# A change to a kernel

A Trainium2 kernel in raw Bass. Each change is traced through the code before it is run; then its result is given, and at the end why.

## The inputs

From the reference program:

~~~python
D_MODEL = 1024
BATCH = 1
SEQ = 512
DEPTH = 2
DEC_BATCH = 8
DEC_SEQ = 4
PAST_LEN = 4096
PAGE_SIZE = 128
CHUNK = 128
A_HEADS = 4
D_A = D_MODEL // 2
A_HEAD_DIM = D_A // A_HEADS
POOL_WINDOWS = (2, 4, 8, 16)
B_GROUPS = len(POOL_WINDOWS)
D_B = D_MODEL // 2
B_GROUP_DIM = D_B // B_GROUPS
POOL_HIST = max(POOL_WINDOWS) - 1
D_C = D_MODEL // 2
CONV_C = 31
D_D = D_MODEL // 2
CONV_D = 3
N_MEM = 256
MEM_HEADS = 4
MEM_HEAD_DIM = D_MODEL // MEM_HEADS
N_GROUPS = 4
EXPERTS_PER_GROUP = 4
N_EXPERTS = N_GROUPS * EXPERTS_PER_GROUP
TOP_K_INNER = 2
D_EXPERT = 512
DN_ALPHA = (2 * DEPTH) ** 0.25
DN_BETA = (8 * DEPTH) ** -0.25
N_EVEN = (DEPTH + 1) // 2
N_ODD = DEPTH // 2
LN_EPS = 1e-5
kernel_name = 'hybrid_gmlp_pool_conformer_shortconv_hmoe_step'
~~~

The reference program's inputs, by name, type and shape:

~~~text
x_prompt: float32 [1, 512, 1024]
x_sample: float32 [8, 4, 1024]
cache_mem_k: float32 [2, 8, 256, 4, 256]
cache_mem_v: float32 [2, 8, 256, 4, 256]
state_pool: float32 [1, 8, 15, 512]
state_conv_c: float32 [1, 8, 30, 512]
state_conv_d: float32 [1, 8, 2, 512]
mem_prompt: float32 [1, 256, 1024]
w_in_ab: float32 [1, 1024, 1536]
ln_v_g: float32 [1, 512]
ln_v_b: float32 [1, 512]
w_spatial: float32 [1, 4, 128, 128]
b_spatial: float32 [1, 4, 128]
w_pool: float32 [1, 4, 128, 128]
pool_scale: float32 [1, 512]
w_out_ab: float32 [1, 1024, 1024]
w_in_cd: float32 [1, 1024, 2560]
conv_c_w: float32 [1, 31, 512]
conv_c_b: float32 [1, 512]
ln_c_g: float32 [1, 512]
ln_c_b: float32 [1, 512]
conv_d_w: float32 [1, 3, 512]
w_out_cd: float32 [1, 1024, 1024]
w_q: float32 [2, 1024, 1024]
w_k: float32 [2, 1024, 1024]
w_v: float32 [2, 1024, 1024]
w_o: float32 [2, 1024, 1024]
w_group: float32 [2, 1024, 4]
b_group: float32 [2, 4]
w_router: float32 [2, 1024, 16]
b_router: float32 [2, 16]
w_gate: float32 [2, 16, 1024, 512]
w_up: float32 [2, 16, 1024, 512]
w_down: float32 [2, 16, 512, 1024]
ln_g: float32 [2, 3, 1024]
ln_b: float32 [2, 3, 1024]
~~~

## The kernel

This version passes the check below. Parts that the changes do not touch are left out, as marked.

~~~python
from contextlib import ExitStack
import concourse.bass as bass
from concourse import mybir
ALU = mybir.AluOpType
ACT = mybir.ActivationFunctionType
AX = mybir.AxisListType.X
F32 = mybir.dt.float32
F32R = mybir.dt.float32r
BF16 = mybir.dt.bfloat16
U32 = mybir.dt.uint32
I32 = mybir.dt.int32
P = 128
def trunk_kernel(nc, a, outs):
    D = a["x_prompt"].shape[2]
    SEQ = a["x_prompt"].shape[1]
    NB, TS = a["x_sample"].shape[0], a["x_sample"].shape[1]
# ... lines 17 to 19 left out
    EXPERTS, FF = a["w_gate"].shape[1], a["w_gate"].shape[3]
    GROUPS = a["w_group"].shape[2]
    PER = EXPERTS // GROUPS
    HIST = a["state_pool"].shape[2]
    HALF = D // 2
    TAPS_C, TAPS_D = a["conv_c_w"].shape[1], a["conv_d_w"].shape[1]
    HC, HDD = TAPS_C - 1, TAPS_D - 1
    KC = D // P
    G4 = HALF // P
    NS = NB * TS
    TOK = SEQ + NS
    TILES = SEQ // P + 1
    LASTT = TILES - 1
# ... lines 33 to 35 left out
    ALPHA = (2 * DEPTH) ** 0.25
    EPS = 1e-5
    QSCALE = HD ** -0.5
    SLOTS = P
    LEVELS = -(-TOK // SLOTS) - 1
    FURTHER = 2 * TOK // SLOTS
    RING = 4
# ... lines 43 to 63 left out
        kind = "spl" if dst_split else "plain"
# ... lines 65 to 127 left out
    def share(semaphore, stages):
        at = 0
# ... lines 130 to 157 left out
    with ExitStack() as ctx:
        def sb(name, shape, dt=F32):
            return ctx.enter_context(nc.sbuf_tensor(name, shape, dt))
        SIGS = {}
        def sig(name):
            name = SHARED.get(name, (name, 0))[0]
            if name not in SIGS:
                SIGS[name] = ctx.enter_context(nc.semaphore("s_" + name))
            return SIGS[name]
        def past(name):
            return SHARED.get(name, (name, 0))[1]
# ... lines 169 to 171 left out
        h = sb("h", [P, TILES, D])
        xhi = sb("xhi", [P, KC, TOK], F32R)
        xlo = sb("xlo", [P, KC, TOK], F32R)
        gb = sb("gb", [P, 2, D])
        ARENA = 11008
        arena = sb("arena", [P, ARENA])
        ident = sb("ident", [P, P])
# ... lines 179 to 189 stand in the diff
        pool_scale = sb("pool_scale", [P, G4])
        CROWS = TAPS_C + TAPS_D + 3
# ... lines 192 to 205 left out
        rt = sb("rt", [P, 8, TILES])
        rw = sb("rw", [P, TILES, 2])
        member = sb("member", [P, TILES, EXPERTS], BF16)
        rank = sb("rank", [P, TILES, EXPERTS])
# ... lines 210 to 221 stand in the diff
        mem_rows = area(0, 2048, "p (m n) -> p m n", m=MT)
        kv_rows = [area(4074 + 1024 * i, 1024) for i in range(2)]
        memT = area(2048, 2048, "p (k n) -> p k n", k=KC)
        kv2_rows = [area(4352 + 1024 * i, 1024) for i in range(2)]
        ZW, SW = HIST + SEQ, HIST + TS
        ZL = ZW + NB * SW
# ... lines 228 to 238 left out
        CW, CSW = HC + SEQ, HC + TS
        CL = CW + NB * CSW
# ... lines 241 to 245 left out
        DW, DSW = HDD + SEQ, HDD + TS
        DL = DW + NB * DSW
# ... lines 248 to 257 left out
        KT = [area(4352 + 2048 * i, 2048, "p (k m) -> p k m", k=KC) for i in range(2)]
# ... lines 259 to 262 left out
        xg = [area(1024 * i, 1024) for i in range(2)]
        silu = area(2048, 512)
        hid = area(2560, 512)
        both = area(5760, 2 * TILES * EXPERTS, "p (j t e) -> p j t e", j=2, t=TILES)
        ye = [area(3072 + 1024 * i, 1024) for i in range(2)]
        hit = [area(5120 + 320 * i, 320).bitcast(BF16).rearrange("p (t n) -> p t n", t=TILES) for i in range(2)]
        logitT = area(6400, 640, p=ROUTE)
        back = [[area(6400 + 2048 * i + 1024 * j, 1024) for j in range(2)] for i in range(2)]
        wr_rows = area(10496, KC * ROUTE, "p (k n) -> p k n", k=KC)
        xgT_hi = xhi[:, :, 0:P]
        xgT_lo = xlo[:, :, 0:P]
# ... lines 274 to 280 stand in the diff
        first_rank = area(10784, FURTHER)
# ... lines 282 to 284 left out
        own = area(10800, TILES * EXPERTS, "p (t e) -> p t e", t=TILES)
# ... lines 286 to 291 stand in the diff
        hidT = area(1024, 512, "p (k n) -> p k n", k=4)
# ... lines 293 to 296 left out
        A_, B_, C_, D_ = range(4)
# ... lines 298 to 300 left out
        def by_head(rows_of):
# ... lines 302 to 307 stand in the diff
            return pair_flat(i).rearrange("p (k n) -> p k n", k=KC)
        block = ctx.enter_context(nc.Block())
        def wait_release(eng, i, shift=0):
            if i >= RING:
                kind, value = ring_release[i - RING]
                eng.wait_ge(sig("lo_made" if kind == "spl" else "plain_used"), value + shift)
        def chained(eng, name):
            n = [0]
            def link(ins):
                n[0] += 1
                ins.then_inc(sig(name), 1)
                eng.wait_ge(sig(name), n[0])
            def mark(ins):
                n[0] += 1
                ins.then_inc(sig(name), 1)
                return n[0]
# ... lines 324 to 351 left out
        def again(l, name):
            return sig(f"again{l}_{name}")
# ... lines 354 to 356 left out
        def _(sp):
            sp.dma_start(mem_rows, a["mem_prompt"][0].rearrange("(m p) n -> p m n", p=P)).then_inc(sig("mem_landed"), 16)
            i_raw = 0
            for u in UNITS:
                if u[0] == "unit":
                    _, key, src, wait_kv = u
                    if wait_kv:
                        if key[1]:
                            sp.wait_ge(sig("tails_stored"), 16 * (1 + NB + 2 * MT))
                        else:
                            for par in range(2):
                                sp.wait_ge(sig(f"kv_stored{par}"), 16 * MT)
                    wait_release(sp, i_raw)
                    for dst, part in src(raw[i_raw % RING][:, :]):
                        sp.dma_start(dst, part).then_inc(sig(f"raw_landed{i_raw % RING}"), 16)
                    i_raw += 1
                    if key == ("wk0", 3):
                        sp.dma_start(h[:, 0:LASTT, :], a["x_prompt"][0].rearrange("(t p) n -> p t n", p=P)).then_inc(sig("x_landed"), 16)
# ... lines 375 to 382 stand in the diff
                    slot = (rb + k) % RING
                    if isinstance(e, int):
                        src = w[e]
                    else:
                        src = w[bass.ds(e, 1)].rearrange("a p k n -> (a p) k n")
                    sp.dma_start(raw[slot][:, :].rearrange("p (k n) -> p k n", k=src.shape[1]), src).then_inc(sig(f"raw_landed{slot}"), 16)
# ... lines 389 to 432 left out
        def _(pe):
# ... lines 434 to 458 left out
            def column_product(tag, name, u, o, pair):
# ... lines 460 to 463 left out
                for k in range(KC):
                    at = k * 256 + o * P
# ... lines 466 to 471 left out
            def half_columns(tag, name, half):
# ... lines 473 to 476 left out
                for o in range(2):
                    for k in range(KC):
                        at = k * 256 + o * P
# ... lines 480 to 495 left out
            def product_then_columns(tag, name, operands_ready, first_half, after_tile=None):
                for t in range(TILES + 1):
# ... lines 498 to 504 left out
                    if t == TILES:
                        pe.wait_ge(sig(tag + "_res"), past(tag + "_res") + TILES)
                        pe.wait_ge(sig(tag + "_hi"), past(tag + "_hi") + 3)
                        pe.wait_ge(sig(tag + "_lo"), past(tag + "_lo") + 3)
# ... lines 509 to 512 left out
            def small_operands():
                pe.wait_ge(sig("small_landed0"), 16 * N_SMALL[0])
                for g in range(G4):
                    mm = pe.transpose(ps[:, 4, g * P:(g + 1) * P], ws_rows[:, g, :], ident[:, :])
                mm.then_inc(sig("ws_tr"), 1)
# ... lines 518 to 524 stand in the diff
            pe.wait_ge(sig("mem_lo"), past("mem_lo") + MT)
            n = 0
# ... lines 527 to 741 left out
            def router(l):
# ... lines 743 to 749 left out
                pe.transpose(ps[0:1, 7, 0:1], ident[0:1, 0:1], ident[0:1, 0:1]).then_inc(again(l, "used"), 1)
                pe.wait_ge(sig(f"member{l}"), past(f"member{l}") + 1)
                for t in range(TILES + 1):
                    for tt in range(min(t + 1, TILES)):
                        mm = pe.matmul(ps[:, 3, t * EXPERTS:(t + 1) * EXPERTS], (before if tt == t else ones)[:, :], member[:, tt, :],
                                       start=(tt == 0), stop=(tt == min(t, LASTT)))
                mm.then_inc(sig(f"rank{l}_mm"), 1)
            def experts(l):
                sb_ = MOE_SPL[l]
                def find_tokens(c, i):
                    n = c + 2 * i
                    pe.wait_ge(sig(f"hit{l}"), past(f"hit{l}") + n + 1)
# ... lines 762 to 768 stand in the diff
                    pe.wait_ge(sig(f"gathered{c % 2}"), 16 * (l * EXPERTS // 2 + c // 2 + 1) + 16 * i)
# ... lines 770 to 776 stand in the diff
                        s = (sb_ + k0 + q) % RING
                        pe.wait_ge(sig("hi_made"), unit_value(sb_, k0 + q, i))
                        pe.wait_ge(sig("lo_made"), unit_value(sb_, k0 + q, i))
                        for kk in range(k_unit):
                            k = q * k_unit + kk
                            for n, (x, w) in enumerate(((hi, whi), (lo, whi), (hi, wlo))):
                                for half in range(nbanks):
                                    at = (kk * nbanks + half) * 512
# ... lines 785 to 787 left out
                def step(c, i):
                    n, k = c + 2 * i, first_unit(c)
                    if c < EXPERTS:
                        pe.wait_ge(sig(f"xg{l}_hi"), past(f"xg{l}_hi") + n + 1)
                        pe.wait_ge(sig(f"xg{l}_lo"), past(f"xg{l}_lo") + n + 1)
                        if c:
                            pe.wait_ge(sig(f"hid{l}"), past(f"hid{l}") + n)
                        expert_product(k, i, 0, xgT_hi, xgT_lo, 4, 1)
                        expert_product(k + 2, i, 1, xgT_hi, xgT_lo, 4, 1)
# ... lines 797 to 802 stand in the diff
                        if c > 1:
                            pe.wait_ge(sig(f"ye{l}"), past(f"ye{l}") + n - 1)
                        expert_product(k, i, 2, hidT_hi, hidT_lo, 2, 2)
                    if c < EXPERTS:
                        pe.wait_ge(sig(f"hid{l}"), past(f"hid{l}") + n + 1)
                        if c:
                            pe.wait_ge(sig(f"hid{l}_lo"), past(f"hid{l}_lo") + n)
# ... lines 810 to 817 stand in the diff
                gathered_columns(0, 0)
# ... lines 819 to 827 left out
            def further(l):
                pe.wait_ge(sig(f"ye{l}"), past(f"ye{l}") + EXPERTS)
                pe.wait_ge(sig(f"hid{l}_lo"), past(f"hid{l}_lo") + EXPERTS)
                pe.wait_ge(sig(f"tok{l}"), past(f"tok{l}") + EXPERTS)
                n = further_blocks(pe, l)
# ... lines 833 to 839 stand in the diff
                    mm.then_inc(again(l, "tr"), 1)
# ... lines 841 to 847 stand in the diff
                    for part in range(2):
                        for q in range(2):
                            pe.wait_ge(again(l, f"landed{q}"), 32 + 48 * i)
                            for kk in range(4):
                                mm = pe.matmul(ps[:, part, :], rowsT[:, 4 * q + kk, :], again_slot(l, 2 * part + q)[:, 512 * kk:512 * kk + 512],
                                               start=(q == 0 and kk == 0), stop=(q == 1 and kk == 3))
                            mm.then_inc(again(l, "used"), 1)
                    pe.wait_ge(again(l, "hid"), 1 + i)
# ... lines 856 to 859 left out
                    for q in range(2):
                        pe.wait_ge(again(l, f"landed{q}"), 48 + 48 * i)
                        for kk in range(2):
                            for half in range(2):
                                at = 1024 * kk + 512 * half
# ... lines 865 to 1002 left out
        def _(act):
# ... lines 1004 to 1150 left out
            def make_hi_moe(l, k, i):
                r, s = MOE_RAW[l] + k, MOE_SPL[l] + k
                act.wait_ge(sig(f"raw_landed{r % RING}"), LANDED[r] + 48 * i)
                act.wait_ge(sig("split_used"), s - RING + 1 + 12 * i)
                act.activation(whi[s % RING][:, :], raw[r % RING][:, :], ACT.Copy).then_inc(sig("hi_made"), 1)
# ... lines 1156 to 1168 left out
            def experts(l):
                def gathered_hi(c, i):
                    n = c + 2 * i
                    act.wait_ge(sig(f"xg{l}_tr"), past(f"xg{l}_tr") + n + 1)
                    act.activation(xgT_hi, pair_chunks(C_), ACT.Copy).then_inc(sig(f"xg{l}_hi"), 1)
                def step(c, i):
                    n, k = c + 2 * i, first_unit(c)
                    if c < EXPERTS:
                        own, nxt = ahead(c)
                        for kk in own:
                            make_hi_moe(l, kk, i)
                        act.wait_ge(sig("split_used"), unit_value(MOE_SPL[l], k + 1, i))
# ... lines 1181 to 1191 stand in the diff
                        par = (c - 1) % 2
                        act.wait_ge(sig("split_used"), unit_value(MOE_SPL[l], down, i))
                        if c > 2:
                            act.wait_ge(sig(f"y{par}_stored"), 16 * (l * EXPERTS // 2 + (c - 1) // 2) + 16 * i)
                        elif l:
                            act.wait_ge(sig(f"y{par}_stored"), 16 * l * EXPERTS // 2)
                        act.activation(ye[par], pair_flat(B_), ACT.Copy).then_inc(sig(f"ye{l}"), 1)
# ... lines 1199 to 1209 stand in the diff
                    step(c, 0)
                with act.Fori(0, EXPERTS // 2 - 3) as i:
# ... lines 1212 to 1216 left out
            def further(l):
                act.wait_ge(sig(f"hid{l}"), past(f"hid{l}") + EXPERTS)
# ... lines 1219 to 1230 left out
            def conv_small():
# ... lines 1232 to 1237 left out
                at = 0
# ... lines 1239 to 1326 left out
        def _(dve):
# ... lines 1328 to 1337 left out
            def statistics(tag, t, m, pieces):
                for n, piece in enumerate(pieces):
                    ins = dve.bn_stats(bn[0:m, n, :], piece)
# ... lines 1341 to 1357 left out
            for g in range(G4):
                ins = dve.tensor_copy(zT[:, g, ZW:ZL].rearrange("p (b s) -> p b s", b=NB)[:, :, 0:HIST],
# ... lines 1360 to 1368 left out
            def pool_group(g):
# ... lines 1370 to 1379 left out
                dve.scalar_tensor_tensor(pz[:, g, SEQ:TOK].rearrange("p (b s) -> p b s", b=NB), s_s, 1.0 / w, z_s, ALU.mult, ALU.subtract)
                link(dve.tensor_tensor(pz[:, g, 0:w - 1], cur[:, HIST:HIST + w - 1], inv_count[:, 0:w - 1], ALU.mult))
                dve.tensor_tensor(pz[:, g, 0:w - 1], pz[:, g, 0:w - 1], zT[:, g, HIST:HIST + w - 1], ALU.subtract).then_inc(sig("pooled"), 1)
            def pooled_lo():
                for g in range(G4):
                    bank = 2 * ((g + 1) % 2)
                    dve.wait_ge(sig("b_hi"), g + 1)
                    dve.scalar_tensor_tensor(xlo[:, G4 + g, 0:SEQ], ps[:, bank, :], pool_scale[:, g:g + 1],
# ... lines 1388 to 1394 stand in the diff
                    m = rows(t)
# ... lines 1396 to 1407 left out
                if t >= 1:
# ... lines 1409 to 1412 left out
                    for g in range(G4):
                        u = uv[tt % 2][0:m, g * P:(g + 1) * P]
                        ins = dve.scalar_tensor_tensor(u, ps[0:m, 4 + tt % 2, g * P:(g + 1) * P], bias[0:m, g:g + 1], u, ALU.add, ALU.mult)
# ... lines 1416 to 1424 left out
            def residual_norm(tag, t, psum_ready):
# ... lines 1426 to 1428 left out
                ins = dve.scalar_tensor_tensor(hv, hv, ALPHA, pair_flat((t + odd(tag)) % 2)[0:m, :], ALU.mult, ALU.add)
# ... lines 1430 to 1444 left out
            def key_copy(l, n):
                key = ("k", l) if n == 0 else ("ks", l, n - 1)
                dst = KT[n % 2]
# ... lines 1448 to 1513 left out
            def router(l):
# ... lines 1515 to 1538 left out
                for j in range(2):
                    ins = dve.tensor_tensor(both[:, j, :, :].rearrange("p t (g k) -> p t g k", g=GROUPS),
# ... lines 1541 to 1543 left out
                dve.tensor_tensor(rt[:, 4, :], rt[:, 3, :], rt[:, 2, :], ALU.subtract).then_inc(sig(f"expert{l}_shift"), 1)
                dve.wait_ge(sig(f"rank{l}_mm"), past(f"rank{l}_mm") + 1)
# ... lines 1546 to 1548 left out
                dve.tensor_scalar(rank[:, :, :], rank[:, :, :], -1.0, None, ALU.add).then_inc(sig(f"ranked{l}"), 1)
            def weights_and_slots(l):
                dve.wait_ge(sig(f"group{l}_exp"), past(f"group{l}_exp") + 1)
                dve.wait_ge(sig(f"expert{l}_exp"), past(f"expert{l}_exp") + 1)
                link(dve.tensor_reduce(rt[:, 1, :], group_exp, AX, ALU.add))
                dve.reciprocal(rt[:, 1, :], rt[:, 1, :])
                link(dve.tensor_scalar(rt[:, 6, :], rt[:, 5, :], 1.0, None, ALU.add))
                link(dve.reciprocal(rt[:, 6, :], rt[:, 6, :]))
                link(dve.tensor_tensor(rw[:, :, 0], rt[:, 6, :], rt[:, 1, :], ALU.mult))
                link(dve.tensor_tensor(rw[:, :, 1], rt[:, 5, :], rw[:, :, 0], ALU.mult))
                by_expert = [P, TILES, EXPERTS]
# ... lines 1560 to 1580 stand in the diff
                    n = c + 2 * i
# ... lines 1582 to 1589 stand in the diff
                    lo_of(xgT_lo, pair_chunks(C_), xgT_hi).then_inc(sig(f"xg{l}_lo"), 1)
# ... lines 1591 to 1612 stand in the diff
                hits(0, 0)
                hits(1, 0)
                tokens(0, 0)
                tokens(1, 0)
# ... lines 1617 to 1627 left out
            def list_blocks(l):
# ... lines 1629 to 1636 left out
                for n in range(4):
                    src, dst, d = total[n % 2], total[(n + 1) % 2], 2 ** n
# ... lines 1639 to 1649 left out
                link(dve.tensor_reduce(first_rank, nth, AX, ALU.add))
                link(dve.tensor_scalar(first_rank, first_rank, 1.0, float(SLOTS), ALU.add, ALU.mult))
                link(dve.tensor_tensor(nth, is_of, iota[:, 0:EXPERTS].unsqueeze(1).to_broadcast(table), ALU.mult))
                with nc.allow_low_precision(reason="whole numbers below 16"):
                    link(dve.tensor_reduce(block_expert[:, :], nth[0:1, :, :], AX, ALU.add))
# ... lines 1655 to 1661 stand in the diff
                    def step(ins):
                        done[0] += 1
                        ins.then_inc(again(l, "own"), 1)
                        dve.wait_ge(again(l, "own"), done[0] + 6 * i)
                    expert = is_of[:, bass.ds(i, 1), :].to_broadcast([P, TILES, EXPERTS])
                    step(dve.tensor_tensor(own, rank[:, :, :], expert, ALU.mult))
                    step(dve.tensor_reduce(own_rank, own, AX, ALU.add))
# ... lines 1669 to 1672 left out
                    dve.tensor_tensor(hit_f, iota[:, :].unsqueeze(1).to_broadcast(marks), own_rank.unsqueeze(2).to_broadcast(marks),
                                      ALU.is_equal).then_inc(again(l, "hit"), 1)
                    dve.wait_ge(again(l, "tok_mm"), 1 + i)
                    with nc.allow_low_precision(reason="whole numbers below 1024"):
                        dve.tensor_reduce(tok_of[0][:, :], ps[:, 7, 0:2], AX, ALU.add).then_inc(again(l, "tok"), 1)
# ... lines 1678 to 1686 left out
                    dve.tensor_tensor(hid, silu, ps[:, 1, :], ALU.mult).then_inc(again(l, "hid"), 1)
# ... lines 1688 to 1694 left out
                        dve.scalar_tensor_tensor(hv, pair_flat(t % 2)[0:m, :], own_gate[0:m, t:t + 1], hv, ALU.mult, ALU.add).then_inc(again(l, "added"), 1)
                    dve.wait_ge(again(l, "added"), 1 + TILES + TILES * i)
                    dve.tensor_copy(spare, own_rank[:, 0:1]).then_inc(again(l, "own"), 1)
# ... lines 1698 to 1851 left out
        def _(pool):
            link = chained(pool, "pool_chain")
            consts = sig("consts")
            link(pool.memset(ident[:, :], 0.0))
            pool.affine_select(out=ident[:, :], in_=ident[:, :], compare_op=ALU.not_equal, fill=1.0, base=0,
                               pattern=[[-1, P]], channel_multiplier=1).then_inc(consts, 1)
            link(pool.memset(before[:, :], 1.0))
            pool.affine_select(out=before[:, :], in_=before[:, :], compare_op=ALU.is_gt, fill=0.0, base=0,
# ... lines 1860 to 1868 stand in the diff
            link(pool.memset(valid[:, :], 1.0))
            pool.affine_select(out=valid[:, LASTT:TILES], in_=valid[:, LASTT:TILES], compare_op=ALU.is_ge, fill=0.0, base=NS - 1,
                               pattern=[[0, 1]], channel_multiplier=-1).then_inc(consts, 1)
            def load_gb(g, b):
                n = g.shape[0]
# ... lines 1874 to 1879 left out
            def add_bias(tag, t, m, out, bias):
                pool.wait_ge(sig(tag + "_gain"), past(tag + "_gain") + t + 1)
                pool.tensor_tensor(out, out, bias, ALU.add).then_inc(sig(tag + "_row"), 1)
            load_gb(a["ln_v_g"][0], a["ln_v_b"][0])
            n = 0
            for out in (o_memk, o_memv):
# ... lines 1886 to 1889 left out
                if n == MT:
                    pool.wait_ge(sig("ws_copied"), past("ws_copied") + 1)
                    pool.affine_select(out=wsT, in_=wsT, compare_op=ALU.is_ge, fill=0.0, base=0,
                                       pattern=[[0, G4], [1, P]], channel_multiplier=-1).then_inc(sig("ws_masked"), 1)
# ... lines 1894 to 1907 left out
            for g in range(G4):
                ins = pool.tensor_copy(flat[:, 0, g, :].rearrange("p (b s) -> p b s", b=NB), zT[:, g, ZW:ZL].rearrange("p (b s) -> p b s", b=NB)[:, :, HIST:])
            ins.then_inc(sig("z_flat"), 1)
            pool.dma_start(o_pool_s[0][:, 0:HIST - TS, :], a["state_pool"][0][:, TS:HIST, :]).then_inc(sig("stored"), 16)
            pool.wait_ge(sig("stored"), 16 * 2)
# ... lines 1913 to 1923 left out
            def experts(l):
                def gather(c, i):
                    n = c + 2 * i
# ... lines 1927 to 1948 stand in the diff
                pool.tensor_tensor(wait_mark[:, 1 + l:2 + l], minus_half[0:1, :], minus_half[0:1, :], ALU.add).then_inc(again(l, "marked"), 1)
                n = further_blocks(pool, l)
                def one_block(i):
# ... lines 1952 to 1958 stand in the diff
                    with pool.Fori(1, FURTHER) as i:
                        with pool.If(n > i):
                            one_block(i)
            def combine(l):
                tag = f"moe{l}"
                pool.wait_ge(sig(f"slots{l}"), past(f"slots{l}") + 1)
                for par in range(2):
                    pool.wait_ge(sig(f"y{par}_stored"), 16 * (l + 1) * EXPERTS // 2)
                def fetch(t):
                    m = rows(t)
# ... lines 1969 to 1975 stand in the diff
                    if t < TILES:
# ... lines 1977 to 1984 left out
                    if l == DEPTH - 1:
                        pool.wait_ge(sig(tag + "_row"), past(tag + "_row") + t)
                        out = y_prompt[0, (t - 1) * P:t * P, :] if t - 1 < LASTT else y_sample.rearrange("b t n -> (b t) n")
                        pool.dma_start(out, h[0:m, t - 1, :]).then_inc(sig("stored"), 16)
            def conv_layer():
                for t in range(TILES):
                    if t == 0:
                        pool.wait_ge(sig("cx"), G4)
                        for g in range(G4):
                            ins = pool.tensor_copy(flat[:, 0, g, :].rearrange("p (b s) -> p b s", b=NB), gluT[:, g, CW:CL].rearrange("p (b s) -> p b s", b=NB)[:, :, HC:])
                        ins.then_inc(sig("flat_ready"), 1)
                        for g in range(G4):
                            ins = pool.tensor_copy(flat[:, 1, g, 0:NB * HDD].rearrange("p (b s) -> p b s", b=NB), cxT[:, g, DW:DL].rearrange("p (b s) -> p b s", b=NB)[:, :, DSW - HDD:])
                        ins.then_inc(sig("flat_ready"), 1)
                    reciprocal_deviation("c", t, rows(t))
                pool.dma_start(o_cc_s[0][:, 0:HC - TS, :], a["state_conv_c"][0][:, TS:HC, :]).then_inc(sig("stored"), 16)
            stores = 2
            for l in range(DEPTH):
                if l:
                    conv_layer()
# ... lines 2005 to 2010 stand in the diff
                pool.dma_start(wr_rows[:, :, GROUPS:ROUTE], a["w_router"][l].rearrange("(k p) n -> p k n", p=P)).then_inc(sig("wr_landed"), 16)
                with nc.allow_non_contiguous_dma(reason="20 words"):
# ... lines 2013 to 2017 left out
                pool.dma_start(h_dram[0:SEQ, :].rearrange("(t p) n -> p t n", p=P), h[:, 0:LASTT, :]).then_inc(sig("h_stored"), 16)
                pool.dma_start(h_dram[SEQ:TOK, :], h[0:NS, LASTT, :]).then_inc(sig("h_stored"), 16)
                next_gb(f"moe{l}", l, 2, [])
                pool.wait_ge(sig(f"o{l}_lo"), past(f"o{l}_lo") + TILES)
                pool.memset(logitT[:, TOK:TILES * P], 0.0).then_inc(sig(f"lg{l}_zeroed"), 1)
# ... lines 2023 to 2041 left out
def kernel(**inputs):
# ... lines 2043 to 2047 left out
    arrays, ins, outs = {}, {}, []
    for name in _INS:
        x = _np.ascontiguousarray(inputs[name])
        arrays[f"in_{name}_dram"] = x
        ins[name] = nc.dram_tensor(f"in_{name}_dram", x.shape, _mybir.dt.from_np(x.dtype), kind="ExternalInput").ap()
    shapes = _out_shapes(arrays and {n: arrays[f"in_{n}_dram"] for n in _INS})
    for i, shape in enumerate(shapes):
        outs.append(nc.dram_tensor(f"out_{i}_dram", tuple(shape), _mybir.dt.float32, kind="ExternalOutput").ap())
# ... lines 2056 to 2058 left out
~~~

## The check

Each version is built for the chip and then run in the instruction-level simulator with its race detector on. The run must end, and the outputs must be finite and agree with the reference within bounds. A version can fail by a data race, a semaphore race, a deadlock, NaN or inf, wrong values, a read of memory that it has not written, or a refusal by the build. The simulator fills memory that was never written with NaN and refuses most reads of bytes that still belong to an earlier tile.

## Change 1, to the kernel above

~~~diff
--- before.py
+++ after.py
@@ -179,11 +179,12 @@
         iota = sb("iota", [P, P])
         before = sb("before", [P, P], BF16)
         ones = sb("ones", [P, P], BF16)
-        tok2 = sb("tok2", [P, TILES, 2], BF16)
+        NOBODY = 2048
+        nobody = sb("nobody", [P, 3], BF16)
+        tok3 = [sb(f"tok3_{i}", [P, TILES, 3], BF16) for i in range(2)]
         valid = sb("valid", [P, TILES])
         minus_half = sb("minus_half", [P, 1])
         falling = sb("falling", [P, 4])
-        slot0 = sb("slot0", [P, EXPERTS])
         inv_count = sb("inv_count", [P, HIST + 1])
         b_rows = sb("b_rows", [P, G4])
         b_rows_s = sb("b_rows_s", [NS, G4])
@@ -210,12 +211,11 @@
         wait_mark = sb("wait_mark", [1, 3])
         blocks = sb("blocks", [1, 1], I32)
         block_expert = sb("block_expert", [1, FURTHER], I32)
-        slot_f = sb("slot_f", [P, TILES, 2])
-        slot_of = sb("slot_of", [P, TILES, 2], U32)
-        tok_of = [sb(f"tok_of{i}", [P, 1], U32) for i in range(2)]
+        indices = sb("indices", [P, 8], U32)
+        row_next, row_mid, row_of, tok_of = [[indices[:, 2 * n + i:2 * n + i + 1] for i in range(2)] for n in range(4)]
         ps = ctx.enter_context(nc.psum_tensor("ps", [P, 8, 512], F32))
         h_dram = nc.dram_tensor("h_rows", [TOK, D], F32, kind="Internal").ap()
-        y_dram = nc.dram_tensor("expert_rows", [EXPERTS * SLOTS, D], F32, kind="Internal").ap()
+        y_dram = nc.dram_tensor("expert_rows", [2 * TOK, D], F32, kind="Internal").ap()
         def area(at, n, pattern=None, p=P, **kw):
             v = arena[0:p, at:at + n]
             return v.rearrange(pattern, **kw) if pattern else v
@@ -274,7 +274,6 @@
         hidT_hi = xhi[:, 0:4, P:2 * P]
         hidT_lo = xlo[:, 0:4, P:2 * P]
         kept = area(5920, TILES * EXPERTS, "p (t e) -> p t e", t=TILES)
-        slot_value = area(6000, TILES * EXPERTS, "p (t e) -> p t e", t=TILES)
         gates = lgt[:, :, 0:EXPERTS]
         tok2_f = lgt[:, :, EXPERTS:EXPERTS + 2]
         is_of = area(10656, FURTHER * EXPERTS, "p (j e) -> p j e", j=FURTHER)
@@ -286,6 +285,7 @@
         own_rank = area(10912, TILES)
         own_gate = area(10920, TILES)
         spare = area(10928, 1)
+        no_rows = area(10656, 256)
         group_exp = area(10936, TILES * GROUPS, "p (t g) -> p t g", t=TILES)
         hit_f = area(5120, TILES * P, "p (t n) -> p t n", t=TILES)
         rowsT = area(4096, 1024, "p (k n) -> p k n", k=KC)
@@ -302,6 +302,9 @@
             return rows_of.rearrange("p c (h n) -> p c h n", h=HEADS)
         def head_columns(x):
             return x[:, :, cols(LASTT)].rearrange("p (h c) n -> p c h n", h=HEADS)
+        def unit_rows(x, k):
+            u, kk = divmod(k, KC // 2)
+            return x.rearrange("p (u r k) -> p u k r", u=2, k=KC // 2)[:, u, kk, :]
         def pair_flat(i):
             return PAIR[i].rearrange("p b n -> p (b n)")
         def pair_chunks(i):
@@ -375,8 +378,8 @@
                         sp.dma_start(h[0:NS, LASTT, :], a["x_sample"].rearrange("b t n -> (b t) n")).then_inc(sig("x_landed"), 16)
                     continue
                 l, rb = u[1], i_raw
-                w_gate = a["w_gate"][l].rearrange("e (u k p) n -> u e p k n", u=2, p=P)
-                w_up = a["w_up"][l].rearrange("e (u k p) n -> u e p k n", u=2, p=P)
+                w_gate = a["w_gate"][l].rearrange("e (u p k) n -> u e p k n", u=2, p=P)
+                w_up = a["w_up"][l].rearrange("e (u p k) n -> u e p k n", u=2, p=P)
                 w_down = a["w_down"][l].rearrange("e (u k p) n -> u e p k n", u=2, p=P)
                 def expert_load(k, i, w, e):
                     wait_release(sp, rb + k, 12 * i)
@@ -518,7 +521,7 @@
                 for g in range(G4):
                     mm = pe.transpose(ps[:, 5, g * P:g * P + NB * HIST], pool_rows[:, g * P:(g + 1) * P], ident[0:NB * HIST, 0:NB * HIST])
                 mm.then_inc(sig("hist_tr"), 1)
-            pe.wait_ge(sig("consts"), 9)
+            pe.wait_ge(sig("consts"), 10)
             for m in range(MT):
                 to_columns("mem", m, P, mem_rows[:, m, :], lambda: pe.wait_ge(sig("mem_landed"), 16))
             pe.wait_ge(sig("mem_hi"), past("mem_hi") + MT)
@@ -762,7 +765,8 @@
                     if c:
                         pe.wait_ge(sig(f"tok{l}"), past(f"tok{l}") + n)
                     for t in range(TILES):
-                        mm = pe.matmul(ps[:, 7, 0:2], hit[c % 2][:, t, :], tok2[:, t, :], start=(t == 0), stop=(t == LASTT))
+                        mm = pe.matmul(ps[:, 7, 0:3], hit[c % 2][:, t, :], tok3[c % 2][:, t, :], start=(t == 0), stop=False)
+                    mm = pe.matmul(ps[:, 7, 0:3], ones[:, :], nobody[:, :], start=False, stop=True)
                     mm.then_inc(sig(f"tok{l}_mm"), 1)
                 def gathered_columns(c, i):
                     n = c + 2 * i
@@ -770,7 +774,7 @@
                     if c:
                         pe.wait_ge(sig(f"xg{l}_lo"), past(f"xg{l}_lo") + n)
                     for k in range(KC):
-                        mm = pe.transpose(pair_chunks(C_)[:, k, :], xg[c % 2][:, k * P:(k + 1) * P], ident[:, :])
+                        mm = pe.transpose(pair_chunks(C_)[:, k, :], unit_rows(xg[c % 2], k), ident[:, :])
                     mm.then_inc(sig(f"xg{l}_tr"), 1)
                 def expert_product(k0, i, bank, hi, lo, k_unit, nbanks):
                     for q in range(2):
@@ -797,6 +801,8 @@
                         k += 4
                     if c < EXPERTS - 1:
                         gathered_columns(c + 1, i)
+                    if c < EXPERTS - 2:
+                        find_tokens(c + 2, i)
                     if c:
                         pe.wait_ge(sig(f"hid{l}_hi"), past(f"hid{l}_hi") + n)
                         pe.wait_ge(sig(f"hid{l}_lo"), past(f"hid{l}_lo") + n)
@@ -810,8 +816,6 @@
                         for k in range(4):
                             mm = pe.transpose(ps[:, 6, k * P:(k + 1) * P], hid[:, k * P:(k + 1) * P], ident[:, :])
                         mm.then_inc(sig(f"hid{l}_tr"), 1)
-                    if c < EXPERTS - 2:
-                        find_tokens(c + 2, i)
                 pe.wait_ge(sig(f"ranked{l}"), past(f"ranked{l}") + 1)
                 find_tokens(0, 0)
                 find_tokens(1, 0)
@@ -833,7 +837,8 @@
                 def one_block(i):
                     pe.wait_ge(again(l, "hit"), 1 + i)
                     for t in range(TILES):
-                        mm = pe.matmul(ps[:, 7, 0:2], hit_f[:, t, :], tok2_f[:, t, :], start=(t == 0), stop=(t == LASTT))
+                        mm = pe.matmul(ps[:, 7, 0:2], hit_f[:, t, :], tok2_f[:, t, :], start=(t == 0), stop=False)
+                    mm = pe.matmul(ps[:, 7, 0:2], ones[:, :], nobody[:, 0:2], start=False, stop=True)
                     mm.then_inc(again(l, "tok_mm"), 1)
                     for t in range(TILES):
                         mm = pe.transpose(pair_flat(C_)[:, t * P:(t + 1) * P], hit_f[:, t, :], ident[:, :])
@@ -841,7 +846,7 @@
                     pe.wait_ge(again(l, "copied"), 1 + 4 * i)
                     pe.wait_ge(again(l, "gathered"), 16 + 16 * i)
                     for k in range(KC):
-                        mm = pe.transpose(pair_chunks(C_)[:, k, :], xg[0][:, k * P:(k + 1) * P], ident[:, :])
+                        mm = pe.transpose(pair_chunks(C_)[:, k, :], unit_rows(xg[0], k), ident[:, :])
                     mm.then_inc(again(l, "tr"), 1)
                     pe.wait_ge(again(l, "copied"), 2 + 4 * i)
                     pe.wait_ge(again(l, "added"), 1 + TILES * i)
@@ -1181,11 +1186,10 @@
                         if c:
                             act.wait_ge(sig(f"hid{l}"), past(f"hid{l}") + n)
                         act.activation(silu, ps[:, 0, :], ACT.Silu).then_inc(sig(f"silu{l}"), 1)
-                        for kk in nxt[0:2]:
-                            make_hi_moe(l, kk, i)
                         if c < EXPERTS - 1:
+                            make_hi_moe(l, nxt[0], i)
                             gathered_hi(c + 1, i)
-                        for kk in nxt[2:]:
+                        for kk in nxt[1 if c < EXPERTS - 1 else 0:]:
                             make_hi_moe(l, kk, i)
                     if c:
                         down = k + 5 if c < EXPERTS else k + 1
@@ -1199,11 +1203,6 @@
                     if c < EXPERTS:
                         act.wait_ge(sig(f"hid{l}_tr"), past(f"hid{l}_tr") + n + 1)
                         act.activation(hidT_hi, ps[:, 6, :].rearrange("p (k n) -> p k n", k=4), ACT.Copy).then_inc(sig(f"hid{l}_hi"), 1)
-                    if c:
-                        act.wait_ge(sig(f"ye{l}"), past(f"ye{l}") + n)
-                        e = n - 1
-                        dst = y_dram[bass.ds(e * SLOTS, P), :] if not isinstance(e, int) else y_dram[e * SLOTS:e * SLOTS + P, :]
-                        act.dma_start(dst, ye[par]).then_inc(sig(f"y{par}_stored"), 16)
                 gathered_hi(0, 0)
                 step(0, 0)
                 for c in range(1, 3):
@@ -1388,7 +1387,7 @@
                                              xhi[:, G4 + g, 0:SEQ].bitcast(F32), ALU.mult, ALU.subtract)
                     dve.scalar_tensor_tensor(xlo[:, G4 + g, SEQ:TOK], ps[:, bank + 1, 0:NS], pool_scale[:, g:g + 1],
                                              xhi[:, G4 + g, SEQ:TOK].bitcast(F32), ALU.mult, ALU.subtract).then_inc(sig("b_lo"), 1)
-            dve.wait_ge(sig("consts"), 9)
+            dve.wait_ge(sig("consts"), 10)
             link(dve.reciprocal(inv_count[:, :], inv_count[:, :]))
             for t in range(TILES + 1):
                 if t < TILES:
@@ -1560,21 +1559,24 @@
                 dve.tensor_tensor(gates, both[:, 0, :, :], rw[:, :, 0:1].to_broadcast(by_expert), ALU.mult)
                 link(dve.tensor_tensor(kept, both[:, 1, :, :], rw[:, :, 1:2].to_broadcast(by_expert), ALU.mult))
                 link(dve.tensor_tensor(gates, gates, kept, ALU.add))
-                dve.tensor_scalar(kept, rank[:, :, :], SLOTS - 0.5, None, ALU.is_lt)
-                link(dve.tensor_tensor(slot_value, rank[:, :, :], slot0[:, :].unsqueeze(1).to_broadcast(by_expert), ALU.add))
+                link(dve.tensor_scalar(kept, rank[:, :, :], SLOTS - 0.5, None, ALU.is_lt))
                 for j in range(2):
-                    link(dve.tensor_tensor(both[:, j, :, :], both[:, j, :, :], kept, ALU.mult))
-                    link(dve.tensor_reduce(rt[:, 6, :], both[:, j, :, :], AX, ALU.add))
-                    link(dve.tensor_tensor(rw[:, :, j], rw[:, :, j], rt[:, 6, :], ALU.mult))
-                    link(dve.tensor_tensor(both[:, j, :, :], both[:, j, :, :], slot_value, ALU.mult))
-                    link(dve.tensor_reduce(slot_f[:, :, j], both[:, j, :, :], AX, ALU.add))
-                dve.tensor_copy(slot_of[:, :, :], slot_f[:, :, :]).then_inc(sig(f"slots{l}"), 1)
+                    ins = dve.tensor_tensor(both[:, j, :, :], both[:, j, :, :], kept, ALU.mult)
+                link(ins)
+                for j in range(2):
+                    ins = dve.tensor_reduce(rt[:, 6 + j, :], both[:, j, :, :], AX, ALU.add)
+                link(ins)
+                for j in range(2):
+                    ins = dve.tensor_tensor(rw[:, :, j], rw[:, :, j], rt[:, 6 + j, :], ALU.mult)
+                ins.then_inc(sig(f"slots{l}"), 1)
             def experts(l):
                 def hits(c, i):
                     n = c + 2 * i
                     if c >= 2:
                         dve.wait_ge(sig(f"tok{l}_mm"), past(f"tok{l}_mm") + n - 1)
-                    r = rank[:, :, n:n + 1] if isinstance(n, int) else rank[:, :, bass.ds(n, 1)]
+                    r, second = ((rank[:, :, n:n + 1], both[:, 1, :, n:n + 1]) if isinstance(n, int) else
+                                 (rank[:, :, bass.ds(n, 1)], both[:, 1, :, bass.ds(n, 1)]))
+                    dve.scalar_tensor_tensor(tok3[c % 2][:, :, 2:3], second, float(TOK), tok3[c % 2][:, :, 0:1], ALU.mult, ALU.add)
                     dve.tensor_tensor(hit[c % 2], iota[:, :].unsqueeze(1).to_broadcast([P, TILES, P]), r.to_broadcast([P, TILES, P]),
                                       ALU.is_equal).then_inc(sig(f"hit{l}"), 1)
                 def tokens(c, i):
@@ -1582,8 +1584,13 @@
                     dve.wait_ge(sig(f"tok{l}_mm"), past(f"tok{l}_mm") + n + 1)
                     if c >= 2:
                         dve.wait_ge(sig(f"gathered{c % 2}"), 16 * (l * EXPERTS // 2 + c // 2) + 16 * i)
-                    with nc.allow_low_precision(reason="whole numbers below 1024"):
+                    with nc.allow_low_precision(reason="whole numbers up to 2048"):
+                        dve.tensor_reduce(row_next[c % 2][:, :], ps[:, 7, 1:3], AX, ALU.add)
                         dve.tensor_reduce(tok_of[c % 2][:, :], ps[:, 7, 0:2], AX, ALU.add).then_inc(sig(f"tok{l}"), 1)
+                def rows_of(c, i):
+                    if c >= 2 or l:
+                        dve.wait_ge(sig(f"y{c % 2}_stored"), 16 * (l * EXPERTS // 2 + c // 2) + 16 * i)
+                    dve.tensor_copy(row_of[c % 2][:, :], row_mid[c % 2][:, :])
                 def gathered_lo(c, i):
                     n = c + 2 * i
                     dve.wait_ge(sig(f"xg{l}_hi"), past(f"xg{l}_hi") + n + 1)
@@ -1591,22 +1598,24 @@
                 def step(c, i):
                     n, k = c + 2 * i, first_unit(c)
                     own, nxt = ahead(c)
-                    if c and c < EXPERTS - 1:
-                        tokens(c + 1, i)
                     make_lo_moe(l, own[0], i)
+                    dve.tensor_copy(row_mid[c % 2][:, :], row_next[c % 2][:, :])
                     if c < EXPERTS - 2:
                         hits(c + 2, i)
-                    for kk in own[1:] + nxt[0:2]:
+                    for kk in own[1:] + nxt[0:1]:
                         make_lo_moe(l, kk, i)
                     dve.wait_ge(sig("split_used"), unit_value(MOE_SPL[l], k + 3, i))
                     dve.wait_ge(sig(f"silu{l}"), past(f"silu{l}") + n + 1)
                     if c:
                         dve.wait_ge(sig(f"hid{l}_tr"), past(f"hid{l}_tr") + n)
                     dve.tensor_tensor(hid, silu, ps[:, 1, :], ALU.mult).then_inc(sig(f"hid{l}"), 1)
+                    if c < EXPERTS - 2:
+                        tokens(c + 2, i)
                     if c < EXPERTS - 1:
                         gathered_lo(c + 1, i)
-                    for kk in nxt[2:]:
+                    for kk in nxt[1:]:
                         make_lo_moe(l, kk, i)
+                    rows_of(c, i)
                     dve.wait_ge(sig(f"hid{l}_hi"), past(f"hid{l}_hi") + n + 1)
                     lo_of(hidT_lo, ps[:, 6, :].rearrange("p (k n) -> p k n", k=4), hidT_hi).then_inc(sig(f"hid{l}_lo"), 1)
                 dve.wait_ge(sig(f"ranked{l}"), past(f"ranked{l}") + 1)
@@ -1655,7 +1664,7 @@
                 dve.tensor_copy(blocks[:, :], upto[0:1, EXPERTS - 1:EXPERTS]).then_inc(sig(f"listed{l}"), 1)
             def further(l):
                 dve.wait_ge(sig(f"scaled{l}"), past(f"scaled{l}") + TILES)
-                dve.tensor_copy(tok2_f, tok2[:, :, :]).then_inc(again(l, "added"), 1)
+                dve.tensor_copy(tok2_f, tok3[0][:, :, 0:2]).then_inc(again(l, "added"), 1)
                 n = further_blocks(dve, l)
                 def one_block(i):
                     done = [0]
@@ -1860,9 +1869,12 @@
                                pattern=[[1, P]], channel_multiplier=-1).then_inc(consts, 1)
             pool.memset(ones[:, :], 1.0).then_inc(consts, 1)
             pool.iota(iota[:, :], pattern=[[1, P]], base=0, channel_multiplier=0, allow_small_or_imprecise_dtypes=True).then_inc(consts, 1)
-            pool.iota(tok2[:, :, 0], pattern=[[P, TILES]], base=0, channel_multiplier=0, allow_small_or_imprecise_dtypes=True)
-            pool.iota(tok2[:, :, 1], pattern=[[0, TILES]], base=0, channel_multiplier=1, allow_small_or_imprecise_dtypes=True).then_inc(consts, 1)
-            pool.iota(slot0[:, :], pattern=[[SLOTS, EXPERTS]], base=0, channel_multiplier=0, allow_small_or_imprecise_dtypes=True).then_inc(consts, 1)
+            link(pool.memset(nobody[:, :], 0.0))
+            pool.memset(nobody[0:1, 0:1], float(NOBODY))
+            pool.memset(nobody[0:1, 2:3], float(NOBODY)).then_inc(consts, 1)
+            for i in range(2):
+                pool.iota(tok3[i][:, :, 0], pattern=[[P, TILES]], base=-NOBODY, channel_multiplier=0, allow_small_or_imprecise_dtypes=True)
+                pool.iota(tok3[i][:, :, 1], pattern=[[0, TILES]], base=0, channel_multiplier=1, allow_small_or_imprecise_dtypes=True).then_inc(consts, 1)
             pool.iota(inv_count[:, :], pattern=[[1, HIST + 1]], base=1, channel_multiplier=0, allow_small_or_imprecise_dtypes=True).then_inc(consts, 1)
             pool.iota(falling[:, :], pattern=[[-1, 4]], base=4, channel_multiplier=0, allow_small_or_imprecise_dtypes=True)
             pool.memset(minus_half[:, :], -0.5).then_inc(consts, 1)
@@ -1927,22 +1939,34 @@
                     pool.wait_ge(sig(f"tok{l}"), past(f"tok{l}") + n + 1)
                     if c >= 2:
                         pool.wait_ge(sig(f"xg{l}_tr"), past(f"xg{l}_tr") + n - 1)
-                    if l or c:
-                        pool.wait_ge(sig("marked"), l * EXPERTS + n)
+                    mark((c if c < 4 else 2 * c - 3) + 4 * i)
+                    pool.indirect_dma_start(xg[c % 2], None, h_dram, bass.IndirectOffsetOnAxis(tok_of[c % 2][:, 0:1], 0),
+                                            bounds_check=TOK - 1, oob_is_err=False).then_inc(sig(f"gathered{c % 2}"), 16)
+                def mark(done):
+                    if l or not isinstance(done, int) or done:
+                        pool.wait_ge(sig("marked"), 2 * l * EXPERTS + done)
                     pool.tensor_tensor(wait_mark[:, 0:1], minus_half[0:1, :], minus_half[0:1, :], ALU.add).then_inc(sig("marked"), 1)
-                    pool.indirect_dma_start(xg[c % 2], None, h_dram, bass.IndirectOffsetOnAxis(tok_of[c % 2][:, 0:1], 0)).then_inc(sig(f"gathered{c % 2}"), 16)
+                def store(c, i):
+                    n, par = c + 2 * i, c % 2
+                    pool.wait_ge(sig(f"hid{l}_lo"), past(f"hid{l}_lo") + n + 1)
+                    pool.wait_ge(sig(f"ye{l}"), past(f"ye{l}") + n + 1)
+                    mark((2 * c + 4 if c < EXPERTS - 3 else c + EXPERTS) + 4 * i)
+                    pool.indirect_dma_start(y_dram, bass.IndirectOffsetOnAxis(row_of[par][:, 0:1], 0), ye[par], None,
+                                            bounds_check=2 * TOK - 1, oob_is_err=False).then_inc(sig(f"y{par}_stored"), 16)
                 def step(c, i):
-                    if c < EXPERTS - 1:
-                        gather(c + 1, i)
+                    if c < EXPERTS - 2:
+                        gather(c + 2, i)
+                    if c:
+                        store(c - 1, i)
                 pool.wait_ge(sig("h_stored"), 32 * (l + 1))
                 gather(0, 0)
                 gather(1, 0)
-                for c in range(1, 3):
+                for c in range(3):
                     step(c, 0)
                 with pool.Fori(0, EXPERTS // 2 - 3) as i:
                     step(3, i)
                     step(4, i)
-                for c in range(EXPERTS - 3, EXPERTS - 1):
+                for c in range(EXPERTS - 3, EXPERTS + 1):
                     step(c, 0)
             def further(l):
                 pool.wait_ge(sig(f"xg{l}_tr"), past(f"xg{l}_tr") + EXPERTS)
@@ -1952,7 +1976,8 @@
                     pool.wait_ge(again(l, "tok"), 1 + i)
                     pool.wait_ge(again(l, "marked"), 1 + i)
                     pool.tensor_tensor(wait_mark[:, 1 + l:2 + l], minus_half[0:1, :], minus_half[0:1, :], ALU.add).then_inc(again(l, "marked"), 1)
-                    pool.indirect_dma_start(xg[0], None, h_dram, bass.IndirectOffsetOnAxis(tok_of[0][:, 0:1], 0)).then_inc(again(l, "gathered"), 16)
+                    pool.indirect_dma_start(xg[0], None, h_dram, bass.IndirectOffsetOnAxis(tok_of[0][:, 0:1], 0),
+                                            bounds_check=TOK - 1, oob_is_err=False).then_inc(again(l, "gathered"), 16)
                 with pool.If(n > 0):
                     one_block(0)
                 with pool.If(n > 1):
@@ -1969,7 +1994,8 @@
                     if t >= 2:
                         pool.wait_ge(sig(tag + "_combined"), past(tag + "_combined") + t - 1)
                     for j in range(2):
-                        pool.indirect_dma_start(back[t % 2][j][0:m, :], None, y_dram, bass.IndirectOffsetOnAxis(slot_of[0:m, t, j:j + 1], 0)).then_inc(sig(f"back_landed{t % 2}"), 16)
+                        at = j * TOK + t * P
+                        pool.dma_start(back[t % 2][j][0:m, :], y_dram[at:at + m, :]).then_inc(sig(f"back_landed{t % 2}"), 16)
                 fetch(0)
                 fetch(1)
                 for t in range(TILES + 1):
@@ -2005,6 +2031,12 @@
                     stores += 1
                     next_gb("out1", 1, 0, [("tails_stored", 16 * (1 + NB + 2 * MT + 3 + NB))])
                 norm_tiles(f"out{l}")
+                if l == 0:
+                    link(pool.memset(no_rows, 0.0))
+                    empty = y_dram.rearrange("r (q n) -> (r q) n", n=256).rearrange("(p s) n -> p s n", p=P)
+                    pool.dma_start(empty, no_rows.unsqueeze(1).to_broadcast([P, empty.shape[1], 256])).then_inc(sig("stored"), 16)
+                    stores += 1
+                    pool.wait_ge(sig("stored"), 16 * stores)
                 if l:
                     pool.wait_ge(sig("lg0_copied"), past("lg0_copied") + 1)
                 pool.dma_start(wr_rows[:, :, 0:GROUPS], a["w_group"][l].rearrange("(k p) n -> p k n", p=P)).then_inc(sig("wr_landed"), 16)
~~~

### Trace

**Step 1: the hunks.**
- Tensors: `tok3` (two), `nobody`, `indices` [P,8] U32 in four pairs; `y_dram` becomes 2·544 = 1088 rows; `slot0`, `slot_f`, `slot_of`, `slot_value` go; `no_rows` is arena 10656..10912.
- `unit_rows`, and gate/up loads as `(u p k)`.
- `consts` waits 9 → 10.
- PE: token product is three columns plus a `nobody` matmul, bank 7, moved before the down product; strided transposes.
- ACT: one next unit before `gathered_hi`; the `y_dram` store leaves.
- DVE: `rt` rows 6 and 7, `slots` on the last `rw` product; `hits` writes `tok3` column 2; `tokens` moves after `hid`; `row_mid`, `row_of` copies.
- Pool: new constants, bounded gathers, indirect stores, new `marked` counts, plain fetches, zero fill of `y_dram`.

**Step 2: constants.** `consts` increments are now ident, before, ones, iota, nobody, tok3[0], tok3[1], inv_count, minus_half, valid: ten, equal to both printed waits. The two small `nobody` memsets follow a linked full memset. Both touch partition 0, so one Q7 core takes them in turn; the second carries the increment.

**Step 3: are the indices exact in bf16?** Column 0 is 128t − 2048, a multiple of 128. Column 2 for a second choice is 128t − 1504, from −1504 = −47·32 to −992 = −31·32: exact. The `ones` product adds 2048 to columns 0 and 2. A hit gives the token 128t+p, and row 544·second+128t+p, at most 1087. An empty slot gives 2048 twice, above both 543 and 1087, and is skipped. Column 2 is never read before `hits` writes it: the STT reads `0:1`, and `further` copies `0:2`.

**Step 4: the accumulation in bank 7.** `start=(t == 0)` opens it, four more add, the `nobody` matmul stops it. As the Trainium skill's PSUM page states, later matmuls add where the bits are set; the same columns are covered. In `further` the last bf16 product adds to fp32 PSUM data, which is a legal target. The reducer reads at most one PSUM tensor.

**Step 5: features.** The load puts feature 512u + 4p + k on partition p. `unit_rows(x, k)` with `divmod(k, 4)` picks 512u + 4r + kk. `expert_product` pairs chunk 4q+kk with unit q, part kk. Same permutation on both sides. `further` uses `4 * q + kk`; its weight loads are left out.

**Step 6: PE and DVE order.** In PE step c, `find_tokens(c+2)` wants `hit` ≥ c+3 and `tok` ≥ c+2. `hits(c+2)` is early in DVE step c, before anything that needs PE's down product; its own wait is `tok_mm` ≥ c+1. `tok` = c+2 came from DVE step c−1 (c=0: the two initial calls). DVE then takes `tokens(c+2)` after `hid`, wanting `tok_mm` ≥ c+3, which PE gives before waiting for anything later of DVE. It also wants gather c complete. No cycle; bank 7 is rewritten only after its read.

**Step 7: Pool counts.** Order: g0 g1 g2 g3 s0 g4 s1 g5 s2. Indices 0,1,2,3,4,5,6,7,8. `gather(4)`: 2·4−3 = 5; `store(0)`: 4; `store(1)`: 6. Loop trip i adds two gathers and two stores, 4i. A middle trip i=2, c=3: g9 at 7+8 = 15 = 2·9−3. Tail: g15 at 27, s12 at 28, s13 = 13+16 = 29, s14 30, s15 31. That is 32 = 2·EXPERTS, the base for layer 1.

**Step 8: do the stores close a cycle?** `store(c-1)` needs `hid_lo` c and `ye` c, from DVE step c−1 and ACT step c. `rows_of(c)` needs y of c−2, stored in Pool step c−1, before which stands `gather(c+1)`, wanting tokens of DVE step c−1. All lie behind. ACT's `ye` overwrite waits for `(c-1)//2` stores of its parity, and the Pool supplies the same count as ACT did. Down products still wait for `ye` n−1.

**Step 9: index lifetimes.** `row_next[c%2]` is rewritten in step c after its copy to `row_mid` at the step's start. `row_of` is rewritten only after the store that reads it landed, and `store` waits for `hid_lo` n+1, incremented after `rows_of(c)`. Is `row_next` complete when DVE reads it back? For c<15 PE waits `tok` before the matmul that a later `tokens` awaits. For c=15 `gathered_lo(15)` depends on gather 15, hence on `tok` 16.

**Step 10: is `row_mid` complete when `rows_of` reads it?** The VectorE page warns that same-engine read-after-write needs a wait or an intervening op. For c<14, `hits` follows the copy and `tokens` awaits its consumer. At c=14 and 15 there is no such pair. What remains are the waits inside `make_lo_moe`, whose text and that of `ahead` are left out. At c=15 the printed semaphores alone do not visibly prove the order, though `hid` stands between the copies, which on the chip removes the hazard by that page. This stays open for a strict detector.

**Step 11: weights.** `kept` is linked, both `both` products precede a link, reductions land in rows 6 and 7 of an eight-row `rt`, then `rw`. `both` stays 0/1 through the experts at 5760..5920, clear of `hit` (5120..5760) and `back` (from 6400). Ranks of 128 or more never hit, and their `rw` is zero.

**Step 12: unwritten memory.** `y_dram` rows nobody stores are fetched times zero. The fill covers 4352 rows of 256 = 128·34, and Pool waits `16 * stores` (48) before any store. `no_rows` starts where `wr_rows` ends (10496+160). `list_blocks` reuses it behind `wr_landed`, issued later. Who held 10656..10912 before `norm_tiles` is in left-out lines. Skipped gather rows keep old `xg` bytes: the area was covered by `mem_rows`. An odd row touches only its own output row, which the store drops; in `further` it is multiplied by a zero hit, harmless if finite.

**Step 13: combine.** `at = j * TOK + t * P` with 32 rows at t=4 ends at 544 or 1088. Both `y*_stored` totals, 16·8·(l+1), are awaited first. Two scatters may be in flight together, but each token/choice pair belongs to one expert, so live rows are disjoint. Only a detector that takes the whole of `y_dram` would object.

**Step 14: forecast.** No certain fault was found. The riskiest new access is the scatter reading `row_of` and `ye`, closed by `pool.wait_ge(sig(f"hid{l}_lo"), past(f"hid{l}_lo") + n + 1)` and the `ye` wait beside it. The residual doubts are a race report on `row_mid` in the last expert, or on overlapping scatters. The version is expected to pass.

Verdict before the run: it passes the check (chance of passing: 69 in 100).

### Result

The version failed with a data race.

~~~text
RaceCondition: Single-core race (core 0)
READ(indices) without proper synchronization with prior op WRITE(indices) which is DVE instruction #554, but this READ is only synchronized with DVE instructions through #553.
Prior Instruction I-10544 : DVE TensorCopy out=[dt.uint32@indices_set+3:[[8, 128], [1, 1]]] in=[dt.uint32@indices_set+1:[[8, 128], [1, 1]]] 
Current Instruction I-10558 : DVE TensorCopy wait:S[s_y1_stored]>=112 out=[dt.uint32@indices_set+5:[[8, 128], [1, 1]]] in=[dt.uint32@indices_set+3:[[8, 128], [1, 1]]] 
~~~

## Trying a fix

Step 10 found this for c=15. The write, #554, fills `row_mid[1]`, column 3; I-10558 reads it in `rows_of(15)`, where 16·7 = 112 on `s_y1_stored` counts older stores. Copying after the existing `hid{l}_hi` wait orders both copies through `hid`, for every c.

~~~diff
--- before.py
+++ after.py
@@ -1616,6 +1616,6 @@
                     for kk in nxt[1:]:
                         make_lo_moe(l, kk, i)
+                    dve.wait_ge(sig(f"hid{l}_hi"), past(f"hid{l}_hi") + n + 1)
                     rows_of(c, i)
-                    dve.wait_ge(sig(f"hid{l}_hi"), past(f"hid{l}_hi") + n + 1)
                     lo_of(hidT_lo, ps[:, 6, :].rearrange("p (k n) -> p k n", k=4), hidT_hi).then_inc(sig(f"hid{l}_lo"), 1)
                 dve.wait_ge(sig(f"ranked{l}"), past(f"ranked{l}") + 1)
~~~

The `hid{l}_hi` count n+1 follows PE's transposes, which follow DVE's `hid` of the same step, issued after the `row_mid` copy. The two waits only change places, so no count moves and no cycle can arise; `hid{l}_lo` still follows `row_of` for the Pool store. The remaining risk is a second fault in the last stores, in `further`, in `combine` or in layer 1, which the stopped run may have hidden. Chance of passing: 80 in 100.

The patched version passed the check.

The pass confirms that `rows_of` below the `hid{l}_hi` wait gives the read a proven write and that this check finds no second fault behind it; the patched version was not run on a chip. The wait makes a real order, so the patch cures the reported fault and keeps the whole change. It gives up one overlap: the `row_of` copy and its store wait can no longer run ahead of ACT's `hidT_hi`. For this check no other printed place needs mending.

## Why change 1 failed

The rule behind the message is that a DVE read of an earlier DVE write needs a wait or an explicit drain that proves the write complete; issue order is not enough for the detector. The pair is new with the change. Up to expert 13 the chain from `hits` to `tokens` covers it, and both calls end at `if c < EXPERTS - 2`. The VectorE page measured that one intervening DVE op removes the stale read, and `hid` stands between the copies, so by that measurement a chip would probably read the right value even without the patch (chip not run).

The trace in hindsight. Step 10 found the exact pair and named the two tail experts: "At c=14 and 15 there is no such pair." It then left the point open, and step 14 counted it as a residual doubt. It leaned on the chip's remedy, an intervening op, although the check is a race detector that wants proof by a wait or an explicit drain.

The printed code could have carried it further. In expert 15 the `hid_tr` wait is for expert 14's transposes, and in the failing version `dve.wait_ge(sig(f"hid{l}_hi"), past(f"hid{l}_hi") + n + 1)` stands below `rows_of(c, i)`. The `split_used` and `silu` waits, the stored wait in `rows_of` and the left-out waits inside `make_lo_moe` remained as possible cover, and nothing printed showed any of them reaching past the copy. That justified forecasting a race report on `row_mid` rather than a pass.

Expert 14 was not reported. What orders it is probably a `make_lo_moe` wait for the next expert's units, in left-out text. Step 14's second doubt, overlapping scatters, is unchanged in the patched version, which passed, so it was no fault for this check.

To carry over. When a new same-engine copy is ordered only through a neighbour that runs under a condition such as `if c < EXPERTS - 2`, trace the trips where the condition is false. For this checker, look for a wait or an explicit drain that proves the write finished, not merely an instruction in between.
